# Recurrent scan, attention and product-key expert layer over 256 tokens

A Trainium2 kernel in Tile, and a series of changes to it. Each change is traced through the code, then its result is given.

Weights stream in pieces: `load_piece` fills one of four `raw` slots by DMA, `round_piece` and `rest_pieces` split it into float32r halves `wH` and `wL`, and `go` multiplies them on TensorE into `pj`, `pr` or `pc` PSUM banks. Work that follows a projection is written as Python generators; `step` advances those in `ends` and `tasks` at most once per pass, which fixes the order in which instructions are traced. Operands of the scan pass through the DRAM tiles `D2` and `DV` and come back in `chain`, which walks four chunks and ends in `epilogue`, while `attend` and `attended` handle the attention heads. Tile derives the semaphores from the traced order and gives each tile a slot of its tag at the first write. Keys such as `("M", k)` and `("C", 0)` in `done` keep a generator or the main loop from tracing a read ahead of its writes.

## The inputs

The reference program's inputs, by name, type and shape:

~~~text
x: float32 [1, 256, 2048]
w_in: float32 [1, 2048, 5248]
mu_prev: float32 [1, 3712]
mu_next: float32 [1, 3712]
w0: float32 [1, 2, 1024]
w2: float32 [1, 2, 96, 1024]
a0: float32 [1, 2, 1024]
a2: float32 [1, 2, 96, 1024]
g2: float32 [1, 256, 1024]
k_k: float32 [1, 1024]
k_a: float32 [1, 1024]
r_k: float32 [1, 16, 64]
lnx_w: float32 [1, 1024]
lnx_b: float32 [1, 1024]
q_norm_w: float32 [1, 64]
k_norm_w: float32 [1, 64]
w_out: float32 [1, 2048, 2048]
norm1_w: float32 [1, 2048]
norm2_w: float32 [1, 2048]
w_pq: float32 [1, 2048, 2048]
sub_keys: float32 [1, 8, 2, 128, 128]
u_tab: float32 [1, 16384, 2048]
v_tab: float32 [1, 16384, 2048]
normf_w: float32 [2048]
~~~

## The kernel

This version passes the check below. Parts that the changes do not touch are left out, as marked.

~~~python
import math
import numpy as np
import concourse.bass as bass
import concourse.tile as tile
from concourse import mybir
F = mybir.dt.float32
R = mybir.dt.float32r
BF = mybir.dt.bfloat16
U32 = mybir.dt.uint32
I32 = mybir.dt.int32
AF = mybir.ActivationFunctionType
OP = mybir.AluOpType
AX = mybir.AxisListType
PSUM = bass.MemoryType.PSUM
DRAM = bass.MemoryType.DRAM
PRM = {}
_o = 0
for _n, _w in (("mp", 30), ("mn", 30), ("w0", 16), ("a0", 16), ("kk", 8), ("ka", 8), ("rk", 8),
               ("lw", 8), ("lb", 8), ("qn", 1), ("kn", 1), ("n1", 16), ("n2", 16)):
    PRM[_n] = (_o, _w)
    _o += _w
NPRM = _o
CST = {}
_o = 0
for _n, _w in (("ident", 128), ("ones", 128), ("bones", 128), ("ml", 64), ("mr", 64),
               ("md", 32), ("h01", 2), ("carry", 256), ("iota", 128)):
    CST[_n] = (_o, _w)
    _o += _w
NCST = _o
RAWB = 4
NSB = 26
AHEAD = 3
ROUTE = 21
IRATE = (3, 4)
STEP = 9999
EXPC = float(np.exp(-0.5))
def constants():
    c = np.zeros((128, NCST), np.float32)
    def put(n, v):
        o, w = CST[n]
        c[:, o:o + w] = v.reshape(128, w)
    p = np.arange(128)
    h, l = p // 64, p % 64
    j = np.arange(64)
    put("ident", np.eye(128))
    put("ones", np.ones((128, 128)))
    put("bones", (h[:, None] == h[None]).astype(float))
    put("ml", (l[:, None] < j[None]).astype(float))
    put("mr", (l[:, None] <= j[None]).astype(float))
    put("md", -(l[:, None] % 32 < np.arange(32)[None]).astype(float))
    put("h01", np.stack([l < 32, l >= 32], 1).astype(float))
    put("carry", np.tile((np.arange(256) % 64 != 0).astype(float), (128, 1)))
    rot = np.zeros((128, 128))
    for q in range(128):
        b = q % 32
        if b < 16:
            rot[q + 16, q] = -1.0
        else:
            rot[q - 16, q] = 1.0
    swp = np.zeros((128, 128))
    swp[p, (p + 64) % 128] = 1.0
    t = np.arange(256)
    inv = (np.float32(10000.0) ** (-np.arange(0, 32, 2, dtype=np.float32) / np.float32(32))).astype(np.float32)
    ang = np.zeros((128, 256), np.float32)
    for q in range(128):
        pos = (t // 64 if (q % 64) < 32 else t % 64).astype(np.float32)
        ang[q] = pos * inv[q % 16]
    put("iota", np.tile(np.arange(128.0), (128, 1)))
    return c, np.concatenate([rot, swp, np.cos(ang), np.sin(ang)], 1).astype(np.float32)
def layout(i):
# ... lines 71 to 84 left out
    def put(n, v):
        a, wd = PRM[n]
        prm[:v.shape[0], a:a + wd] = v
# ... lines 88 to 99 left out
    put("qn", np.tile(f("q_norm_w")[0], 2)[:, None])
    put("kn", np.tile(f("k_norm_w")[0], 2)[:, None])
# ... lines 102 to 106 left out
    o["l2"] = np.ascontiguousarray(l2.transpose(2, 1, 0, 3))
    o["g2"] = np.ascontiguousarray(f("g2")[0].reshape(2, 128, 4, 256).transpose(2, 1, 0, 3))
    o["wout"] = np.ascontiguousarray(f("w_out")[0].reshape(16, 128, 16, 128).transpose(2, 1, 0, 3))
    o["wpq"] = np.ascontiguousarray(f("w_pq")[0].reshape(16, 128, 16, 128).transpose(2, 1, 0, 3))
    o["sk"] = np.ascontiguousarray(f("sub_keys")[0].reshape(16, 128, 128).transpose(2, 0, 1))
    o["u"] = np.ascontiguousarray(f("u_tab")[0].reshape(128, 128, 16, 128).transpose(1, 3, 2, 0))
    o["v"] = np.ascontiguousarray(f("v_tab")[0].reshape(128, 16, 8, 4, 512).transpose(1, 3, 0, 2, 4))
    o["nf"] = f("normf_w").reshape(1, 2048)
    return o
class Counted:
    def __init__(self, engine):
        self.engine, self.n = engine, 0
    def __getattr__(self, name):
        f = getattr(self.engine, name)
        def run(*args, **kw):
            size = lambda x: math.prod(x.shape[1:]) if hasattr(x, "shape") else 0
            self.n += 60 + max(map(size, args[:2]))
            return f(*args, **kw)
        return run
def body(tc, a, out, dbg={}):
    nc = tc.nc
    V, S, G, T = Counted(nc.vector), nc.scalar, nc.gpsimd, nc.tensor
    open_pools = []
    def pool(name, bufs=1, space=None, side=None):
        kw = {k: v for k, v in (("space", space), ("side", side)) if v is not None}
        if space is None or space == PSUM:
            kw["reuse_waits"] = "tile"
        c = tc.tile_pool(name=name, bufs=bufs, **kw)
        p = c.__enter__()
        open_pools.append((p, c))
        return p
    def close(*ps_):
        for q in ps_:
            i = [x[0] for x in open_pools].index(q)
            open_pools.pop(i)[1].__exit__(None, None, None)
    def tap(name, t):
        if name in dbg:
            nc.sync.dma_start(dbg[name], t)
    def mm(o, l, r, start=True, stop=True):
        T.matmul(o, l, r, start=start, stop=stop, skip_group_check=True)
    def act(o, i, f=AF.Copy, **kw):
        S.activation(o, i, f, **kw)
    def tt(e, o, x, y, op):
        e.tensor_tensor(o, x, y, op=op)
    const = pool("const")
    cst = const.tile([128, NCST], F)
    prm = const.tile([128, NPRM], F)
    nc.sync.dma_start(prm, a["prm"])
    C = lambda n: cst[:, CST[n][0]:CST[n][0] + CST[n][1]]
    Pm = lambda n, j=0, w=1: prm[:, PRM[n][0] + j:PRM[n][0] + j + w]
    ident, ones, bones = C("ident"), C("ones"), C("bones")
    der = const.tile([128, 30 + 16 + 16 + 8 + 8], F)
# ... lines 159 to 170 left out
    rstdb = const.tile([128, 256], F)
    xtp = pool("xtp", side="right")
    def hole(k, shape, dt=F):
        return (xtp if k < 4 else ldp).tile(shape, dt, name=f"h{k}")
    yp = pool("yp", side="right")
    sgl = yp.tile([128, 2, 256], F)
    def mm3(ps, sH, sL, mH, mL, start, stop):
        mm(ps, sH, mH, start, False)
        mm(ps, sH, mL, False, False)
        mm(ps, sL, mH, False, stop)
    def rsqrt(pool_, o, x, n, scale, add, guard=None):
        w = pool_.tile([128, 4, n], F, name=f"rs{n}")
# ... lines 183 to 187 left out
        for it in range(3):
            tt(V, q, y, y, OP.mult)
            tt(V, q, q, h, OP.mult)
            V.scalar_tensor_tensor(o if it == 2 else y, q, 1.5, y, op0=OP.add, op1=OP.mult)
        if guard is not None:
            V.tensor_scalar(o, o, guard, None, op0=OP.min)
    def spread(p, s):
        for b in range(2):
            T.transpose(p[:, b * 128:(b + 1) * 128], s[:, b], ident)
    pp = pool("pp", 2, PSUM)
    ps = pool("ps", 1, PSUM)
    NB = {"pr": 2, "pt": 1, "pc": 3}
    def bank(tag="pr"):
        return ps.tile([128, 512], F, name=tag, bufs=NB[tag])
    def pj(w=256):
        return pp.tile([128, w], F, name="pj")
    two = lambda p: p.rearrange("p (a b) -> p a b", a=2)
    stp = pool("st2")
    todo, raws, hl = [], {}, {}
    at_ = {"load": 0, "split": 0, "rest": 0, "use": 0}
    def load_piece():
        i = at_["load"]
        raws[i] = stp.tile([128, 8, 128], F, name="raw", bufs=RAWB)
        todo[i][0](raws[i])
        at_["load"] += 1
    def round_piece():
        i = at_["split"]
        H = stp.tile([128, 8, 128], R, name="wH", bufs=AHEAD + 1)
        L = stp.tile([128, 8, 128], R, name="wL", bufs=AHEAD + 1)
        act(H, raws[i])
        hl[i] = (H, L)
        at_["split"] += 1
    def rest_pieces():
        while at_["rest"] < at_["split"]:
            i = at_["rest"]
            H, L = hl[i]
            tt(todo[i][2], L, raws.pop(i), H.bitcast(F), OP.subtract)
            at_["rest"] += 1
    def split_piece():
        round_piece()
        rest_pieces()
    def go(late=False):
        i = at_["use"]
        while at_["load"] < min(len(todo), i + AHEAD + RAWB):
            if at_["load"] >= at_["split"] + RAWB:
                split_piece()
            load_piece()
        while at_["split"] < min(len(todo), i + AHEAD + 1):
            round_piece()
        if not late:
            rest_pieces()
        todo[i][1](*hl.pop(i))
        at_["use"] += 1
    def from_rows(src):
        return lambda raw: nc.sync.dma_start(raw, src)
    tasks, ends = [], []
    def step(late=False):
        now = list(ends)
        ends.clear()
        V.n = 0
        for t in now:
            next(t)
        if late:
            go(True)
        for t in list(tasks):
            tasks.remove(t)
            if next(t, StopIteration) is not StopIteration:
                tasks.append(t)
            if V.n >= STEP:
                break
        tasks[:0] = now
    xp, done, zs, sgl_, tl_ = {}, set(), {}, [], []
    def x_block(n, c, evict):
        def use(H, L):
            if c == 0:
                xp[n] = bank()[:, :256] if n == 24 else pj()
            for k in range(8):
                mm3(xp[n], H[:, k], L[:, k], xS[:, c + k, 0], xS[:, c + k, 1], c + k == 0, c + k == 15)
            if c:
                ends.append(evict(n, xp.pop(n)))
        return from_rows(a["win"][n, :, c:c + 8, :]), use, V
    def shift(n, p, zs):
        z = pools.get("at2", wk).tile([128, 256], F, name="z", bufs=3)
        tt(V, z, p, rstdb, OP.mult)
        act(zs, z, AF.Identity, scale=c0[:, n:n + 1])
        yield
        V.scalar_tensor_tensor(zs[:, 1:], z[:, :-1], Pm("mp", n), zs[:, 1:], op0=OP.mult, op1=OP.add)
        V.scalar_tensor_tensor(zs[:, :-1], z[:, 1:], Pm("mn", n), zs[:, :-1], op0=OP.mult, op1=OP.add)
    def ev_lora(n, p):
        if n == 24:
            tl_.append(wk.tile([128, 4, 256], F, name="tl"))
        t = tl_[0][:, n - 24] if n < 28 else sgl[:, n - 28]
        yield from shift(n, p, t)
        yield
        if n < 26:
            act(t, t, AF.Tanh)
        if n == 27:
            done.add("tl")
        elif n > 27:
            act(t, t, AF.Tanh, scale=0.5)
            G.tensor_scalar(t, t, 0.5, 0.5, op0=OP.mult, op1=OP.add)
            done.add(n)
    def ev_unit(n, p):
        nm, u, i = "rkv"[n // 8], n % 8 // 2, n % 2
        if i == 0:
            zs[nm, u] = wk.tile([128, 2, 256], F, name="z" + nm, bufs=2)
        yield from shift(n, p, zs[nm, u][:, i])
        done.add((n,))
    def ev_attn(n, p):
        g = (n - 30) // 2
        if g not in zA:
            zA[g] = (at if g in (0, 4) else pools["at2"]).tile([128, 2, 256], F, name=f"zA{g}")
        tt(V, zA[g][:, n % 2], p, rstdb, OP.mult)
        done.add((n,))
        yield
    pv2, vA, zA, pools = [], [], {}, {}
    def v_piece(c):
        def use(H, L):
            if c == 0:
                pv2.extend(pj() for _ in range(2))
                vA.append(at.tile([128, 2, 256], F, name="vA"))
            H, L = (t.rearrange("p (a b) n -> p a (b n)", b=2) for t in (H, L))
            for k in range(4):
                kk_ = 4 * c + k
                for b in range(2):
                    s = slice(b * 128, (b + 1) * 128)
                    mm3(pv2[b], xS[:, kk_, 0, s], xS[:, kk_, 1, s], H[:, k], L[:, k], kk_ == 0, kk_ == 15)
            if c == 3:
                for b in range(2):
                    act(vA[0][:, b], pv2[b], AF.Identity, scale=rstd[:, b])
                done.add("V")
        return (lambda raw: nc.sync.dma_start(raw.rearrange("p (a b) n -> p a (b n)", b=2),
                                              a["wv"][:, 4 * c:4 * c + 4, :])), use, V
    def out_attn(n):
        def use(H, L):
            p = pj()
            for k in range(8):
                mm3(p, H[:, k], L[:, k], yS[0][:, 8 + k, 0], yS[0][:, 8 + k, 1], k == 0, k == 7)
            ends.append(add_out([(n, p)]))
        return from_rows(a["wout"][n, :, 8:16, :]), use, V
    def add_out(ps_):
        for n, p in ps_:
            tt(V, x2(n), p, x2(n), OP.add)
        yield
    def two_rows(m, c):
        def load(raw):
            nc.sync.dma_start(raw.rearrange("p (n k) m -> p n k m", n=2),
                              a["wout"][2 * m:2 * m + 2, :, c:c + 4, :].rearrange("n p k m -> p n k m"))
        return load
    def out_scan(m):
        def use(H, L):
            o = []
            for i in range(2):
                p = bank()[:, :256] if i else pj()
                for k in range(4):
                    mm3(p, H[:, 4 * i + k], L[:, 4 * i + k], yS[0][:, k, 0], yS[0][:, k, 1], k == 0, k == 3)
                o.append((2 * m + i, p))
            ends.append(add_out(o))
        return two_rows(m, 0), use, V
    sqs = {}
    def square_sum(n):
        for b in range(2):
            mm(pss[:, b:b + 1], sqs[n][:, b * 128:(b + 1) * 128], ones[:, 0:1], n + b == 3, n == 15)
    def late(m):
        def use(H, L):
            for i in range(2):
                n = 2 * m + i
                p = bank()[:, :256] if n % 2 else pj()
                for k in range(4):
                    mm3(p, H[:, 4 * i + k], L[:, 4 * i + k], yS[0][:, 4 + k, 0], yS[0][:, 4 + k, 1], k == 0, k == 3)
                if n:
                    rest(n - 1)
                tt(V, x2(n), p, x2(n), OP.add)
                act(hh[:, n, 0], x2(n), AF.Copy, scale=Pm("n2", n))
                if n % 4 == 0:
                    sq[0] = s2p.tile([128, 4, 256], F, name="sq", bufs=2)
                act(sq[0][:, n % 4], x2(n), AF.Square)
        return two_rows(m, 4), use, V
    def rest(n):
        V.scalar_tensor_tensor(hh[:, n, 1], x2(n), Pm("n2", n), hh[:, n, 0].bitcast(F), op0=OP.mult, op1=OP.subtract)
        if n % 4 == 3:
            sqs[n] = s2p.tile([128, 256], F, name="sm", bufs=2)
            V.tensor_reduce(sqs[n], sq[0].rearrange("p k t -> p t k"), axis=AX.X, op=OP.add)
    sq = [None]
    LOW = -3.4e38
    qs, qp = {}, {}
    def wide(p, H, L, c):
        for k in range(8):
            mm(p, H[:, k], hh[:, c + k].rearrange("p x t -> p (x t)"), c + k == 0, False)
            mm(p[:, 0:256], L[:, k], hh[:, c + k, 0], False, c + k == 15)
    def query(n, c):
        def use(H, L):
            if c == 0:
                qp[n] = bank() if n % 2 else pj(512)
            wide(qp[n], H, L, c)
            if c:
                p = qp.pop(n)
                qs[n] = s2p.tile([128, 256], F, name="q", bufs=3)
                act(qs[n], p[:, 256:512])
                tt(V, qs[n], p[:, 0:256], qs[n], OP.add)
        return from_rows(a["wpq"][n, :, c:c + 8, :]), use, G
    def top16(vo, io, x, w):
        V.max(vo[:, 0:8], x)
        V.max_index(io[:, 0:8], vo[:, 0:8], x)
        V.match_replace(w, vo[:, 0:8], x, LOW)
        V.max(vo[:, 8:16], w)
        V.max_index(io[:, 8:16], vo[:, 8:16], w)
    scs = {}
    def scores_of(n):
        p = bank("pc").rearrange("p (a b) -> p a b", b=128)
        for b in range(2):
            mm(p[:, b], qs[n][:, b * 128:(b + 1) * 128], skT[:, n])
        scs[n] = skp.tile([128, 2, 128], F, name="sc", bufs=2)
        for b in range(2):
            act(scs[n][:, b], p[:, b], AF.Copy, scale=rstd2[:, b])
    def search(n, b):
        w = skp.tile([128, 128], F, name="mr", bufs=2)
        top16(val[:, b, n], idx[:, b, n], scs[n][:, b], w)
    SX, sp = [], []
    Sb, upp = {}, {}
    def up(i, j, c, eng):
        def use(H, L):
            if c == 0:
                upp[i, j] = bank() if j else pj(512)
            p = upp[i, j]
            wide(p, H, L, c)
            if c:
                if not j:
                    Sb[i] = SX[0][:, i % NSB] if i % NSB < 16 else sp[0].tile([128, 2, 256], F, name="S")
                act(Sb[i][:, j], p[:, 256:512])
                tt(V, Sb[i][:, j], p[:, 0:256], Sb[i][:, j], OP.add)
        return from_rows(a["u"][2 * i + j, :, c:c + 8, :]), use, eng
    pd = {}
    def down(g, dc, e0, eng):
        last = g == 15 and dc == 3
        def part(b, e0, H, L):
            aH, aL = aHL[g]
            t = slice(b * 128, (b + 1) * 128)
            for e in range(2):
                mm3(pd[0][b], aH[:, e0 + e, t], aL[:, e0 + e, t], H[:, e], L[:, e], e0 + e == 0, e0 + e == 7)
        def use(H, L):
            H, L = (t.rearrange("p (e a) b -> p e (a b)", e=2) for t in (H, L))
            if e0 == 0:
                pd[0] = [bank("pc") for _ in range(2)]
            if last and e0 == 4:
                pd[1] = H, L
                return
            for b in range(2):
                if last and e0 == 6:
                    part(b, 4, *pd[1])
                part(b, e0, H, L)
                if e0 == 6:
                    o = acc[:, b, dc * 512:(dc + 1) * 512]
                    tt(V, o, pd[0][b], o, OP.add)
                    if g == 15:
                        finish(b, dc, o)
# ... lines 444 to 450 left out
    NQ = len(todo)
    todo += [x_block(n, c, ev_attn) for n in range(32, 38) for c in (0, 8)]
    todo += [x_block(n, c, ev_lora) for n in (28, 29) for c in (0, 8)]
    NX = len(todo)
    todo += [out_attn(n) for n in range(16)]
    NA = len(todo)
    todo += [out_scan(m) for m in range(8)]
    NO = len(todo)
# ... lines 459 to 473 left out
    xS = actp.tile([128, 16, 2, 256], R, name="xy")
    yB = pool("yB")
    yb = yB.tile([128, 8, 256], F, name="yb")
    pro = pool("pro", side="right")
    xrs = [pro.tile([128, 4, 256], F, name=f"xr{c}") for c in range(4)]
    def tokens(c):
        for k in range(4):
            n = 4 * c + k
            act(xS[:, n, 0], xrs[c][:, k], AF.Copy, scale=Pm("n1", n))
            V.scalar_tensor_tensor(xS[:, n, 1], xrs[c][:, k], Pm("n1", n), xS[:, n, 0].bitcast(F),
                                   op0=OP.mult, op1=OP.subtract)
    def squares(c):
        sq = pro.tile([128, 4, 256], F, name="xq", bufs=2)
        act(sq, xrs[c], AF.Square)
        sm = pro.tile([128, 256], F, name="xs", bufs=4)
        V.tensor_reduce(sm, sq.rearrange("p k t -> p t k"), axis=AX.X, op=OP.add)
        return sm
# ... lines 491 to 503 left out
    rstd = const.tile([128, 2, 1], F)
# ... lines 505 to 527 left out
    step()
    def headsum(pl, sq, s1, scale, add, guard=None, bt="pr"):
        p = bank(bt)[:, :8].rearrange("p (b i h) -> p b i h", b=2, i=2)
        for b in range(2):
            for i in range(2):
                mm(p[:, b, i], sq[:, i, b * 128:(b + 1) * 128], bones[:, 0:128:64], b + i == 0, True)
        rsqrt(pl, s1, p.rearrange("p b i h -> p (b i h)"), 8, scale, add, guard)
    def headspread(s2, s1, bt="pr"):
        p = two(bank(bt))
        for i in range(2):
            for b in range(2):
                T.transpose(p[:, i, b * 128:(b + 1) * 128],
                            s2[:, 4 * b + 2 * i:4 * b + 2 * i + 2].rearrange("p h n -> p (h n)"), ident)
        return p
    def widen(pl, s1, name, bufs=1):
        s2 = pl.tile([128, 8, 64], F, name=name, bufs=bufs)
        act(s2, s1[:, :, None].to_broadcast([128, 8, 64]))
        return s2
    D2 = [dr.tile([4, 128, 4, 8, 64], F, name=f"D{u}") for u in range(4)]
    DV = [dr.tile([4, 128, 4, 64], F, name=f"V{u}") for u in range(4)]
    own = [slice(0, 64), slice(64, 128)]
    oth = own[::-1]
    Ptp = [wk.tile([128, 4, 65], F, name=f"Pt{i}") for i in range(2)]
    for i in range(2):
        V.memset(Ptp[i][:, :, 0:1], 1.0)
    def rev(t, d):
        return t[:, ::-1] if d else t
    c4 = lambda t: t.rearrange("p (c n) -> p c n", n=64)
    bc4 = lambda n, s: C(n)[s, None, :].to_broadcast([C(n)[s].shape[0], 4, C(n).shape[1]])
    ALL = slice(0, 128)
    tri, pcs, kks, ksums, los = {}, {}, {}, {}, {}
    def heads_of(u):
        if u % 2 == 0:
            k = u // 2
            tri[k] = (ldp.tile([128, 32, 32], F, name="L21", bufs=2), ldp.tile([128, 32, 32], F, name="Ld"))
            pcs[k] = ldp.tile([128, 2, 4, 4], F, name="Pc", bufs=2)
        zk = zs["k", u]
        kk = kks[u] = wk.tile([128, 2, 256], F, name="kk", bufs=2)
        kq = ksums[u] = wk.tile([128, 2, 256], F, name="ks", bufs=2)
# ... lines 567 to 570 left out
        s1 = wk.tile([128, 8], F, name="s1")
# ... lines 572 to 578 left out
    def all_heads():
        for u in range(4):
            while not ((9 + 2 * u,) in done and (u < 2 or ("P", u - 2) in done)):
                yield
            yield from heads_of(u)
            yield
    def operands(u, i, d):
# ... lines 586 to 588 left out
        tile_ = lambda shape, n: wk.tile(shape, F, name=f"{n}{i}")
# ... lines 590 to 618 left out
        AK = tile_([128, 4, 3, 64], "AK")
        pk = tile_([128, 4, 7, 64], "pk")
        tt(V, AK[:, :, 0], c4(rev(av, d)), c4(iP), OP.mult)
        tt(V, AK[:, :, 1], c4(rev(kd, d)), c4(iP), OP.mult)
        act(AK[own[1], :, 2], AK[own[1], :, 0])
        tt(V, pk[:, :, 0], c4(rev(kk[:, i], d)), Pt[:, :, 0:64], OP.mult)
        tt(V, pk[:, :, 6], c4(rev(zr[:, i], d)), Pt[:, :, 1:], OP.mult)
        if d:
            tt(V, ksum[:, i], ksum[:, i], kd, OP.add)
# ... lines 628 to 632 left out
        yield
        while turn:
            yield
        turn.add(1)
        vf = vp.rearrange("p c n -> p (c n)")
        p = bank()
        for w in range(4):
            T.transpose(p[:, w * 128:(w + 1) * 128], vf[:, w * 64:w * 64 + 128], ident)
        Ah = [[AK[s, c, h:h + 2].rearrange("p a n -> p (a n)") for h, s in enumerate(own)] for c in range(4)]
        ph = [bank("pc").rearrange("p (c n) -> p c n", c=4) for _ in own]
        for c in range(4):
            for h, s in enumerate(own):
                mm(ph[h][:, c], Ah[c][h], pk[s, c, 0:7:6])
        pa = [bank(t)[:, :256].rearrange("p (c n) -> p c n", c=4) for t in ("pc", "pt")]
        for c in range(4):
            for h, s in enumerate(own):
                T.transpose(pa[h][:, c], Ah[c][h], ident[s, s])
        p = p.rearrange("p (w h n) -> p w h n", w=4, h=2)
        Vm = tile_([128, 4, 64], "Vm")
        for h in range(2):
            act(Vm[oth[h]], p[oth[h], :, h])
        nc.sync.dma_start(DV[u][:, :, ch].rearrange("w p n -> p w n"), Vm)
        yield
        yield
        g = 16 * (u % 2) + 4 * ch
        for h, s in enumerate(own):
            p = ph[h]
            tt(V, pk[oth[h], :, 1], p[oth[h], :, 0:64], bc4("ml", oth[h]), OP.mult)
            tt(V, pk[:, :, 2 + h], p[:, :, 64:128], bc4("mr", ALL), OP.mult)
            act(L21[64 * h:64 * h + 32, g:g + 4], p[64 * h:64 * h + 32, :, 32:64], AF.Copy, scale=-1.0)
            for b in range(2):
                q = slice(64 * h + 32 * b, 64 * h + 32 * b + 32)
                act(Ld[q, :, g:g + 4], p[q, :, 32 * b:32 * b + 32].rearrange("p g t -> p t g"))
        for h in range(2):
            act(pk[:, :, 4 + h], pa[h])
        turn.clear()
        D = D2[u][:, :, ch].rearrange("c p x n -> p c x n")
        nc.sync.dma_start(D[own[0], :, 0:7], pk[own[0]])
        for x, y in ((slice(0, 1), slice(1, 2)), (slice(1, 2), slice(0, 1)), (slice(2, 7), slice(2, 7))):
            nc.sync.dma_start(D[own[1], :, x], pk[own[1], :, y])
        fin[u] = fin.get(u, 0) + 1
    half, turn = set(), set()
    fin = {}
    def operand_tasks():
        last = {}
        for u in range(4):
            while not (("head", u) in done and "tl" in done):
                yield
            for d in range(2):
                los[u, d] = wk.tile([96, 2, 256], F, name=f"lo{d}")
                nc.sync.dma_start(los[u, d], a["l2"][u][:, d::2])
            for d in range(2):
                for i in range(2):
                    while i in last and last[i] not in half:
                        yield
                    last[i] = (u, i, d)
                    tasks.append(operands(u, i, d))
                    for _ in range(3):
                        yield
# ... lines 692 to 727 left out
    def merge(k):
        L21 = tri[k][0]
        T1, T2 = inv[k]
        for j, u in enumerate((2 * k, 2 * k + 1)):
            TT = hole(2, [128, 16, 64])
# ... lines 733 to 758 left out
    def inverses():
        for k in range(2):
            while fin.get(2 * k + 1, 0) < 4:
                yield
            rate = IRATE[k]
            for n, _ in enumerate(inverse(k)):
                if n % rate == rate - 1:
                    yield
            yield
            yield from merge(k)
    rope = at.tile([128, 768], F, name="rope")
    nc.sync.dma_start(rope, a["rope"])
    RP = {"rot": rope[:, 0:128], "swp": rope[:, 128:256], "cos": rope[:, 256:512], "sin": rope[:, 512:768]}
    kW = at.tile([128, 2, 256], F, name="kW")
    c2 = lambda n: RP[n][:, None, :].to_broadcast([128, 2, 256])
    def qk_block(n, w):
        z = zA[n]
        q = at.tile([128, 2, 256], F, name="aq")
# ... lines 777 to 779 left out
        s1 = at.tile([128, 8], F, name="s1")
# ... lines 781 to 788 left out
        q = at.tile([128, 2, 256], F, name="aq")
# ... lines 790 to 808 left out
    def scores(e):
# ... lines 810 to 814 left out
        if hq == 0:
            sms_[g] = at2.tile([128, 2, 4], F, name="sm", bufs=2)
# ... lines 817 to 819 left out
        mx = at2.tile([128, 2], F, name="mx", bufs=2)
        V.tensor_reduce(mx, p, axis=AX.X, op=OP.max)
        V.tensor_scalar(mx, mx, -0.125, None, op0=OP.mult)
        pes[e] = at2.tile([128, 2, 256], F, name="pe", bufs=2)
# ... lines 824 to 826 left out
    def turned(e):
        p = two(bank())
        pe = pes.pop(e)
        for sb in range(2):
            for b in range(2):
                T.transpose(p[:, sb, b * 128:(b + 1) * 128], pe[:, b, sb * 128:(sb + 1) * 128], ident)
        pts[e] = pools["at2"].tile([128, 2, 256], F, name="pt", bufs=2)
        act(pts[e], p)
    def values(e):
        g, hq = divmod(e, 4)
        if hq == 0:
            pys[g] = bank("pt").rearrange("p (b a n) -> p b a n", a=4, n=64)
        py, pt = pys[g], pts.pop(e)
        for b in range(2):
            for sb in range(2):
                mm(py[:, b, hq], pt[:, sb, b * 128:(b + 1) * 128], vA[0][:, sb, g * 64:(g + 1) * 64],
                   sb == 0, sb == 1)
        if hq == 3:
            yA[g] = zA[g].rearrange("p b (a n) -> p b a n", n=64)
            V.reciprocal(sms_[g], sms_[g])
            tt(V, yA[g], py, sms_[g][:, :, :, None].to_broadcast([128, 2, 4, 64]), OP.mult)
    yA = {}
    def attend():
        while not ("at2" in pools and "V" in done and ("qk", 0) in done):
            yield
        for e in range(18):
# ... lines 853 to 857 left out
            if e < 16:
                while ("qk", g) not in done:
                    yield
                scores(e)
            yield
    def attended():
        for g in range(4):
            while not (g in yA and yS):
                yield
            y = yA[g].rearrange("p b a n -> p b (a n)")
            p = two(bank())
            for j in range(2):
                for b in range(2):
                    T.transpose(p[:, j, b * 128:(b + 1) * 128], y[:, b, j * 128:(j + 1) * 128], ident)
            s = slice(8 + 2 * g, 10 + 2 * g)
            act(yS[0][:, s, 0], p)
            tt(V, yS[0][:, s, 1], p, yS[0][:, s, 0].bitcast(F), OP.subtract)
            yield
        done.add("A")
    QD = nc.scalar
    heads8 = [(j, ch, h) for j in range(2) for ch in range(4) for h in range(2)]
    p8 = lambda: bank("pc").rearrange("p (j c n) -> p j c n", j=2, c=4)
    def chunk_load(us, c):
        PK = [pools["ck"].tile([128, 4, 8, 64], F, name="PK", bufs=4) for _ in us]
        VV = pools["ck"].tile([128, 2, 4, 2, 64], F, name="VV", bufs=2)
        for j, u in enumerate(us):
            QD.dma_start(PK[j], D2[u][c])
            for h in range(2):
                QD.dma_start(VV[oth[h], j, :, h], DV[u][(c + h) % 4, oth[h]])
        return PK, VV
    def chain(k):
        us, Pc = (2 * k, 2 * k + 1), pcs[k]
        rwc = pools["rwc"]
        heads = heads8
        y = ldp.tile([128, 32, 32], F, name="L21", bufs=2)
        y = y.rearrange("p (j i a) b -> p j i (a b)", j=2, i=2).rearrange("p j i (c n) -> p j i c n", n=64)
        N = None
        nxt = chunk_load(us, 0)
        yield
        for c in range(4):
            PK, VV = nxt
            if c < 3:
                nxt = chunk_load(us, c + 1)
            pX = p8()
            for j, ch, h in heads:
                r = ALL if c else oth[h]
                mm(pX[own[h], j, ch], PK[j][r, ch, h], VV[r, j, ch, h])
            X = rwc.tile([128, 2, 4, 64], F, name="X")
            act(X, pX)
            yield
            pY = p8()
            if c:
                for j, ch, h in heads:
                    mm(pY[own[h], j, ch], N[own[h], j, ch], PK[j][own[h], ch, 6], j + ch == 0, False)
            pU = p8()
            for j, ch, h in heads:
                mm(pU[own[h], j, ch], PK[j][own[h], ch, 7], X[own[h], j, ch])
            act(VV[own[0], :, :, 0], pU[own[0]], AF.Copy, scale=-1.0)
            V.tensor_scalar(VV[own[1], :, :, 1], pU[own[1]], -1.0, None, op0=OP.mult)
            yield
            if c < 3:
                pN = p8()
                for j, ch, h in heads:
                    mm(pN[own[h], j, ch], PK[j][:, ch, 4 + h], VV[:, j, ch, h])
                N2 = rwc.tile([128, 2, 4, 64], F, name="N", bufs=2)
                pcb = Pc[:, :, :, c:c + 1].to_broadcast([128, 2, 4, 64])
                if c:
                    tt(V, N2, pN, N, OP.add)
                tt(V, N2, N2 if c else pN, pcb, OP.mult)
                N = N2
                for h in range(2):
                    V.tensor_copy(nxt[1][own[h], :, :, h], N[own[h]])
            for j, ch, h in heads:
                mm(pY[own[h], j, ch], VV[:, j, ch, h], PK[j][:, ch, 2 + h], not c, True)
            yf, yw = y[:, :, :, c], y[:, :, :, 3 - c, ::-1]
            if c < 2:
                act(yf, pY[:, :, 0:2])
                act(yw, pY[:, :, 2:4])
            else:
                tt(V, yf, pY[:, :, 0:2], yf, OP.add)
                tt(V, yw, pY[:, :, 2:4], yw, OP.add)
            yield
        yield from close_chain(k, us, y)
    def close_chain(k, us, y):
        es = [epilogue(u, y[:, j].rearrange("p a c n -> p a (c n)")) for j, u in enumerate(us)]
        while k and ("C", 0) not in done:
            yield
        for _ in es[0]:
            next(es[1], None)
            yield
        for _ in es[1]:
            pass
        done.add(("C", k))
    def epilogue(u, y):
        rwc = pools["rwc"]
        j_ = u % 2
        p = bank("pc")
        mm(p, bones, y)
        V.scalar_tensor_tensor(y, two(p), -1.0 / 64, y, op0=OP.mult, op1=OP.add)
        q = rwc.tile([128, 2, 256], F, name=f"g2{j_}")
        act(q, y, AF.Square)
        yield
        s1 = rwc.tile([128, 8], F, name=f"s1{j_}")
        headsum(rwc, q, s1, 1.0 / 64, 64e-5, bt="pc")
        s2 = q.rearrange("p i t -> p (i t)").rearrange("p (g n) -> p g n", n=64)
        act(s2, s1[:, :, None].to_broadcast([128, 8, 64]))
        yield
        tt(V, y, y, headspread(s2, s1, bt="pc"), OP.mult)
        for i in range(2):
            j = 2 * u + i
            act(y[:, i], y[:, i], AF.Identity, scale=Pm("lw", j), bias=Pm("lb", j))
        g2 = rwc.tile([128, 2, 256], F, name=f"g2{j_}")
        nc.sync.dma_start(g2, a["g2"][u])
        yield
        yield
        while not (yS and {28, 29} <= done):
            yield
        p = bank("pc")
        for i in range(2):
            for k in range(2):
                mm(p[:, i * 256:(i + 1) * 256], g2[:, k, i * 128:(i + 1) * 128], sgl[:, k], k == 0, k == 1)
        gt = rwc.tile([128, 2, 256], F, name=f"g2{j_}")
        act(gt, two(p))
        yield
        tt(V, y, y, yb[:, 2 * u:2 * u + 2], OP.add)
        tt(V, y, y, gt, OP.mult)
        s = slice(2 * u, 2 * u + 2)
        act(yS[0][:, s, 0], y)
        tt(V, yS[0][:, s, 1], y, yS[0][:, s, 0].bitcast(F), OP.subtract)
    def chains():
        for k in range(2):
            while not (("M", k) in done and "ck" in pools):
                yield
            yield from chain(k)
    x2T = []
    x2 = lambda n: x2T[n // 4][:, n % 4]
    yS = []
    def reorder():
        while ("P", 3) not in done:
            yield
        close(wk)
        pools["at2"] = pool("at2", side="right")
        pools["rwc"] = pool("rwc", 1)
        pools["ck"] = pool("ck")
        while ("M", 1) not in done:
            yield
        for k in range(4):
            x2T.append(hole(k, [128, 4, 256]))
            nc.sync.dma_start(x2T[k], a["xT"][:, 4 * k:4 * k + 4])
    tasks += [all_heads(), operand_tasks(), bonuses(), inverses(), reorder(), all_qk(), attend(), attended(), chains()]
    slots = 0
    while at_["use"] < NO or ("C", 1) not in done:
        i = at_["use"]
        ok = i < NO
        if i == NX and not yS:
            yS.append(actp.tile([128, 16, 2, 256], R, name="xy"))
        if NX <= i < NA:
            ok = "A" in done and bool(x2T)
        elif NA <= i < NO:
            ok = ("C", 0) in done
        for u in range(2, 4):
            if 8 + 12 * u < i < NX and ("P", u - 2) not in done:
                ok = False
        if NQ < i < NX and "at2" not in pools:
            ok = False
        slots += 1
        if "at2" in pools and i < NX and slots % 2:
            ok = False
        step(ok)
        rest_pieces()
    step()
    close(pools["ck"], pools["rwc"], pools["at2"], at, ldp, yB)
    close(yp)
    accp = pool("accp", side="right")
    hhp = pool("hhp", side="right")
    hh = hhp.tile([128, 16, 2, 256], R, name="hh")
    tk = pool("tk", side="right")
    skp = pool("skp", side="right")
    s2p = pool("s2p", side="right")
    pss = bank("pc")
    skT = skp.tile([128, 16, 128], F, name="skT")
    val = tk.tile([128, 2, 16, 16], F, name="val")
    idx = tk.tile([128, 2, 16, 16], U32, name="idx")
    for m in range(8):
        go()
        if m in (4, 6):
            square_sum(2 * m - 5)
    nc.sync.dma_start(skT, a["sk"])
    rstd2 = const.tile([128, 2, 1], F)
    rb2 = const.tile([128, 256], F, name="rstdb")
    cds, heads = {}, []
    best = tk.tile([128, 2, 8, 16], F, name="best")
    bix = tk.tile([128, 2, 8, 16], U32, name="bix")
    def sums(h, b):
        v, w = val[:, b, 2 * h], val[:, b, 2 * h + 1]
        cd = cds[h, b] = tk.tile([128, 80], F, name="cd", bufs=3)
        act(cd[:, 0:16], w, AF.Identity, bias=v[:, 0:1])
        for i in range(1, 8):
            act(cd[:, 8 + 8 * i:16 + 8 * i], w[:, 0:8], AF.Identity, bias=v[:, i:i + 1])
        act(cd[:, 72:80], v[:, 8:16], AF.Identity, bias=w[:, 0:1])
    def second():
        for h, b in list(cds):
            w = tk.tile([128, 80], F, name="mr2", bufs=2)
            top16(best[:, b, h], bix[:, b, h], cds.pop((h, b)), w)
        if heads:
            sums(*heads.pop(0))
    def find(n, b):
        search(n, b)
        if n % 2:
            heads.append((n // 2, b))
# ... lines 1068 to 1087 left out
    hk = accp.tile([128, 3, 256], F, name="hk")
    ees = [tk.tile([128, 3, 128], F, name="ee", bufs=2) for _ in range(2)]
    acc = accp.tile([128, 2, 2048], F, name="acc")
    SX.append(actp.tile([128, 16, 2, 256], F, name="xy"))
    def turn(b, c):
        p = bank("pc")
        for j in range(4):
            T.transpose(p[:, j * 128:(j + 1) * 128], x2T[c][:, j, b * 128:(b + 1) * 128], ident)
        act(acc[:, b, c * 512:(c + 1) * 512], p)
    def route(b):
# ... lines 1098 to 1101 left out
        gs = tk.tile([128, 8], F, name="gs")
# ... lines 1103 to 1107 left out
        row, col = (tk.tile([128, 128], U32, name=n) for n in ("row", "col"))
        V.tensor_scalar(row, bx, 3, None, op0=OP.logical_shift_right)
        V.tensor_scalar(col, bx, 7, None, op0=OP.bitwise_and)
        mx, i0, g8 = (tk.tile([128, 128], F, name=n) for n in ("mx", "i0", "g8"))
# ... lines 1112 to 1116 left out
        ix = [tk.tile([128, 8, 16], BF, name=f"ix{x}") for x in range(2)]
# ... lines 1118 to 1124 left out
        for x in range(2):
            oh = tk.tile([128, 8, 16, 16], BF, name="oh", bufs=2)
# ... lines 1127 to 1136 left out
    def numbers(b, x):
        exs[b, x] = tk.tile([128, 8, 16, 16], BF, name="ex", bufs=2)
        act(exs[b, x], idx[:, b].rearrange("p (h x) k -> p h x k", x=2)[:, :, x, :, None].to_broadcast([128, 8, 16, 16]))
    def route_end(b):
        p = bank("pc").rearrange("p (a b) -> p a b", b=128)
        for x in range(3):
            T.transpose(p[:, x], ees[b][:, x], ident)
        act(hk[:, :, b * 128:(b + 1) * 128], p[:, 0:3])
    rows = tk.tile([128, 16, 16], BF, name="rows")
    act(rows, C("iota")[:, 0:16, None].to_broadcast([128, 16, 16]))
    shift = tk.tile([128, 3], F, name="shift")
    for i, v in enumerate((-72.0, -1.0, 8.0)):
        G.memset(shift[:, i:i + 1], v)
    def both():
        for b in range(2):
            yield from route(b)
# ... lines 1153 to 1186 left out
    gd = gdr.tile([16, 128, 128, 16], F, name="gd")
    oo, gcs = {}, {}
    def hot(x):
        o1 = gp.tile([128, 4, 128], F, name="o1", bufs=3)
        o2 = gp.tile([128, 4, 128], F, name="o2", bufs=3)
        tt(V, o1, C("iota")[:, None, :].to_broadcast([128, 4, 128]),
           hk[:, 0, 4 * x:4 * x + 4, None].to_broadcast([128, 4, 128]), OP.is_equal)
        for j in range(4):
            V.tensor_scalar(o2[:, j], C("iota"), hk[:, 1, 4 * x + j:4 * x + j + 1], hk[:, 2, 4 * x + j:4 * x + j + 1],
                            op0=OP.is_equal, op1=OP.mult)
        oo[x] = o1, o2
    def gate(x):
        c, q = divmod(x, 4)
        if q == 0:
            gcs[c] = gp.tile([128, 128, 16], F, name="gc", bufs=2)
        o1, o2 = oo.pop(x)
        p = bank("pc").rearrange("p (a b) -> p a b", b=128)
        for j in range(4):
            mm(p[:, j], o1[:, j], o2[:, j])
        act(gcs[c][:, :, 4 * q:4 * q + 4].rearrange("p e t -> p t e"), p)
        if q == 3:
            nc.sync.dma_start(gd[c], gcs.pop(c))
# ... lines 1209 to 1218 left out
    ss = fp.tile([128, 2, 4], F, name="ss")
    nfb = []
    gs, aHL = {}, {}
    def finish(b, c, o):
        fq = sp[0].tile([128, 512], F, name="S")
# ... lines 1224 to 1227 left out
        fo = sp[0].tile([128, 512], F, name="S")
        tt(V, fo, o, nfb[c], OP.mult)
        rf = fp.tile([128, 1], F, name=f"rf{b}")
# ... lines 1231 to 1236 left out
    def gate_load(g):
        gs[g] = [hole(2 * (g % 2) + k, [128, 8, 8, 16]) for k in range(2)]
        for k in range(2):
            nc.sync.dma_start(gs[g][k], gd[8 * k:8 * k + 8, :, 8 * g:8 * g + 8, :].rearrange("c p e t -> p c e t"))
    def norm(g, q):
        tt(V, Sb[4 * g + q], Sb[4 * g + q], rb2[:, None].to_broadcast([128, 2, 256]), OP.mult)
    def gelu(g, q):
        act(Sb[4 * g + q], Sb[4 * g + q], AF.Gelu)
    def weigh(g, q):
        s = Sb[4 * g + q]
        for k in range(2):
            sv = s[:, :, k * 128:(k + 1) * 128].rearrange("p j (c t) -> p j c t", t=16)
            tt(V, sv, sv, gs[g][k][:, :, 2 * q:2 * q + 2].rearrange("p c j t -> p j c t"), OP.mult)
    def round_(g, q):
        if q == 0:
            aHL[g] = [ep.tile([128, 8, 256], R, name=n, bufs=2) for n in ("aH", "aL")]
        act(aHL[g][0][:, 2 * q:2 * q + 2], Sb[4 * g + q])
    def remain(g, q):
        aH, aL = aHL[g]
        tt(V, aL[:, 2 * q:2 * q + 2], Sb.pop(4 * g + q), aH[:, 2 * q:2 * q + 2].bitcast(F), OP.subtract)
# ... lines 1257 to 1289 left out
    for g in range(16):
# ... lines 1291 to 1303 left out
        if g == 10:
            for c in range(4):
                nfb.append(sp[0].tile([128, 512], F, name="S"))
# ... lines 1307 to 1310 left out
def kernel(**inputs):
    import concourse.bacc as bacc
    from concourse.bass_utils import run_bass_kernel_spmd
    arrays = layout(inputs)
    nc = bacc.Bacc("TRN2", target_bir_lowering=False, num_devices=1)
    aps = {n: nc.dram_tensor(n, v.shape, mybir.dt.from_np(v.dtype), kind="ExternalInput").ap()
           for n, v in arrays.items()}
    out = nc.dram_tensor("out", (256, 2048), F, kind="ExternalOutput").ap()
    with tile.TileContext(nc, schedule_with_timeline_sim=True) as tc:
        body(tc, aps, out)
    r = run_bass_kernel_spmd(nc, [arrays], core_ids=[0])
    return r.results[0]["out"].reshape(1, 256, 2048)
~~~

## The check

Each version is built for the chip and then run in the instruction-level simulator with its race detector on. The run must end, and the outputs must be finite and agree with the reference within bounds. A version can fail by a data race (a PSUM bank conflict among them), a semaphore race, a deadlock, NaN or inf, wrong values, a read of memory that it has not written, or a refusal by the build. The simulator fills memory that was never written with NaN and refuses most reads of bytes that still belong to an earlier tile. Tile gives a tile its slot at its first write; tiles of one tag take their slots in the order in which the code first writes them, while other ready work may be reordered; a deadlock over slots is found when the kernel is built.

## Change 1, to the kernel above

This one passes the check and is taken as given; a later change starts from it.

~~~diff
--- before.py
+++ after.py
@@ -32,7 +32,7 @@
 AHEAD = 3
 ROUTE = 21
 IRATE = (3, 4)
-STEP = 9999
+STEP = 2000
 EXPC = float(np.exp(-0.5))
 def constants():
     c = np.zeros((128, NCST), np.float32)
@@ -204,58 +204,42 @@
     two = lambda p: p.rearrange("p (a b) -> p a b", a=2)
     stp = pool("st2")
     todo, raws, hl = [], {}, {}
-    at_ = {"load": 0, "split": 0, "rest": 0, "use": 0}
+    at_ = {"load": 0, "split": 0, "use": 0}
     def load_piece():
         i = at_["load"]
         raws[i] = stp.tile([128, 8, 128], F, name="raw", bufs=RAWB)
         todo[i][0](raws[i])
         at_["load"] += 1
-    def round_piece():
+    def split_piece():
         i = at_["split"]
+        raw = raws.pop(i)
         H = stp.tile([128, 8, 128], R, name="wH", bufs=AHEAD + 1)
         L = stp.tile([128, 8, 128], R, name="wL", bufs=AHEAD + 1)
-        act(H, raws[i])
+        act(H, raw)
+        tt(todo[i][2], L, raw, H.bitcast(F), OP.subtract)
         hl[i] = (H, L)
         at_["split"] += 1
-    def rest_pieces():
-        while at_["rest"] < at_["split"]:
-            i = at_["rest"]
-            H, L = hl[i]
-            tt(todo[i][2], L, raws.pop(i), H.bitcast(F), OP.subtract)
-            at_["rest"] += 1
-    def split_piece():
-        round_piece()
-        rest_pieces()
-    def go(late=False):
+    def go():
         i = at_["use"]
         while at_["load"] < min(len(todo), i + AHEAD + RAWB):
             if at_["load"] >= at_["split"] + RAWB:
                 split_piece()
             load_piece()
         while at_["split"] < min(len(todo), i + AHEAD + 1):
-            round_piece()
-        if not late:
-            rest_pieces()
+            split_piece()
         todo[i][1](*hl.pop(i))
         at_["use"] += 1
     def from_rows(src):
         return lambda raw: nc.sync.dma_start(raw, src)
-    tasks, ends = [], []
-    def step(late=False):
-        now = list(ends)
-        ends.clear()
+    tasks = []
+    def step():
         V.n = 0
-        for t in now:
-            next(t)
-        if late:
-            go(True)
         for t in list(tasks):
             tasks.remove(t)
             if next(t, StopIteration) is not StopIteration:
                 tasks.append(t)
             if V.n >= STEP:
                 break
-        tasks[:0] = now
     xp, done, zs, sgl_, tl_ = {}, set(), {}, [], []
     def x_block(n, c, evict):
         def use(H, L):
@@ -264,10 +248,10 @@
             for k in range(8):
                 mm3(xp[n], H[:, k], L[:, k], xS[:, c + k, 0], xS[:, c + k, 1], c + k == 0, c + k == 15)
             if c:
-                ends.append(evict(n, xp.pop(n)))
+                tasks.append(evict(n, xp.pop(n)))
         return from_rows(a["win"][n, :, c:c + 8, :]), use, V
     def shift(n, p, zs):
-        z = pools.get("at2", wk).tile([128, 256], F, name="z", bufs=3)
+        z = pools.get("at2", wk).tile([128, 256], F, name="z", bufs=2)
         tt(V, z, p, rstdb, OP.mult)
         act(zs, z, AF.Identity, scale=c0[:, n:n + 1])
         yield
@@ -323,7 +307,7 @@
             p = pj()
             for k in range(8):
                 mm3(p, H[:, k], L[:, k], yS[0][:, 8 + k, 0], yS[0][:, 8 + k, 1], k == 0, k == 7)
-            ends.append(add_out([(n, p)]))
+            tasks.append(add_out([(n, p)]))
         return from_rows(a["wout"][n, :, 8:16, :]), use, V
     def add_out(ps_):
         for n, p in ps_:
@@ -338,11 +322,11 @@
         def use(H, L):
             o = []
             for i in range(2):
-                p = bank()[:, :256] if i else pj()
+                p = pj()
                 for k in range(4):
                     mm3(p, H[:, 4 * i + k], L[:, 4 * i + k], yS[0][:, k, 0], yS[0][:, k, 1], k == 0, k == 3)
                 o.append((2 * m + i, p))
-            ends.append(add_out(o))
+            tasks.append(add_out(o))
         return two_rows(m, 0), use, V
     sqs = {}
     def square_sum(n):
@@ -885,6 +869,7 @@
             for h in range(2):
                 QD.dma_start(VV[oth[h], j, :, h], DV[u][(c + h) % 4, oth[h]])
         return PK, VV
+    first = {}
     def chain(k):
         us, Pc = (2 * k, 2 * k + 1), pcs[k]
         rwc = pools["rwc"]
@@ -892,12 +877,14 @@
         y = ldp.tile([128, 32, 32], F, name="L21", bufs=2)
         y = y.rearrange("p (j i a) b -> p j i (a b)", j=2, i=2).rearrange("p j i (c n) -> p j i c n", n=64)
         N = None
-        nxt = chunk_load(us, 0)
+        nxt = first.pop(k) if k in first else chunk_load(us, 0)
         yield
         for c in range(4):
             PK, VV = nxt
             if c < 3:
                 nxt = chunk_load(us, c + 1)
+            elif k == 0 and ("M", 1) in done:
+                first[1] = chunk_load((2, 3), 0)
             pX = p8()
             for j, ch, h in heads:
                 r = ALL if c else oth[h]
@@ -937,11 +924,7 @@
                 tt(V, yf, pY[:, :, 0:2], yf, OP.add)
                 tt(V, yw, pY[:, :, 2:4], yw, OP.add)
             yield
-        yield from close_chain(k, us, y)
-    def close_chain(k, us, y):
         es = [epilogue(u, y[:, j].rearrange("p a c n -> p a (c n)")) for j, u in enumerate(us)]
-        while k and ("C", 0) not in done:
-            yield
         for _ in es[0]:
             next(es[1], None)
             yield
@@ -951,25 +934,22 @@
     def epilogue(u, y):
         rwc = pools["rwc"]
         j_ = u % 2
+        g2 = rwc.tile([128, 2, 256], F, name=f"g2{j_}")
+        nc.sync.dma_start(g2, a["g2"][u])
         p = bank("pc")
         mm(p, bones, y)
         V.scalar_tensor_tensor(y, two(p), -1.0 / 64, y, op0=OP.mult, op1=OP.add)
-        q = rwc.tile([128, 2, 256], F, name=f"g2{j_}")
+        q = rwc.tile([128, 2, 256], F, name="N", bufs=2)
         act(q, y, AF.Square)
         yield
         s1 = rwc.tile([128, 8], F, name=f"s1{j_}")
         headsum(rwc, q, s1, 1.0 / 64, 64e-5, bt="pc")
-        s2 = q.rearrange("p i t -> p (i t)").rearrange("p (g n) -> p g n", n=64)
-        act(s2, s1[:, :, None].to_broadcast([128, 8, 64]))
+        s2 = widen(rwc, s1, "N", 2)
         yield
         tt(V, y, y, headspread(s2, s1, bt="pc"), OP.mult)
         for i in range(2):
             j = 2 * u + i
             act(y[:, i], y[:, i], AF.Identity, scale=Pm("lw", j), bias=Pm("lb", j))
-        g2 = rwc.tile([128, 2, 256], F, name=f"g2{j_}")
-        nc.sync.dma_start(g2, a["g2"][u])
-        yield
-        yield
         while not (yS and {28, 29} <= done):
             yield
         p = bank("pc")
@@ -1023,9 +1003,9 @@
         slots += 1
         if "at2" in pools and i < NX and slots % 2:
             ok = False
-        step(ok)
-        rest_pieces()
-    step()
+        if ok:
+            go()
+        step()
     close(pools["ck"], pools["rwc"], pools["at2"], at, ldp, yB)
     close(yp)
     accp = pool("accp", side="right")
~~~

## Change 2, on top of change 1

~~~diff
--- before.py
+++ after.py
@@ -1,4 +1,3 @@
-import math
 import numpy as np
 import concourse.bass as bass
 import concourse.tile as tile
@@ -32,7 +31,6 @@
 AHEAD = 3
 ROUTE = 21
 IRATE = (3, 4)
-STEP = 2000
 EXPC = float(np.exp(-0.5))
 def constants():
     c = np.zeros((128, NCST), np.float32)
@@ -113,19 +111,9 @@
     o["v"] = np.ascontiguousarray(f("v_tab")[0].reshape(128, 16, 8, 4, 512).transpose(1, 3, 0, 2, 4))
     o["nf"] = f("normf_w").reshape(1, 2048)
     return o
-class Counted:
-    def __init__(self, engine):
-        self.engine, self.n = engine, 0
-    def __getattr__(self, name):
-        f = getattr(self.engine, name)
-        def run(*args, **kw):
-            size = lambda x: math.prod(x.shape[1:]) if hasattr(x, "shape") else 0
-            self.n += 60 + max(map(size, args[:2]))
-            return f(*args, **kw)
-        return run
 def body(tc, a, out, dbg={}):
     nc = tc.nc
-    V, S, G, T = Counted(nc.vector), nc.scalar, nc.gpsimd, nc.tensor
+    V, S, G, T = nc.vector, nc.scalar, nc.gpsimd, nc.tensor
     open_pools = []
     def pool(name, bufs=1, space=None, side=None):
         kw = {k: v for k, v in (("space", space), ("side", side)) if v is not None}
@@ -233,13 +221,9 @@
         return lambda raw: nc.sync.dma_start(raw, src)
     tasks = []
     def step():
-        V.n = 0
         for t in list(tasks):
-            tasks.remove(t)
-            if next(t, StopIteration) is not StopIteration:
-                tasks.append(t)
-            if V.n >= STEP:
-                break
+            if next(t, StopIteration) is StopIteration:
+                tasks.remove(t)
     xp, done, zs, sgl_, tl_ = {}, set(), {}, [], []
     def x_block(n, c, evict):
         def use(H, L):
@@ -869,7 +853,6 @@
             for h in range(2):
                 QD.dma_start(VV[oth[h], j, :, h], DV[u][(c + h) % 4, oth[h]])
         return PK, VV
-    first = {}
     def chain(k):
         us, Pc = (2 * k, 2 * k + 1), pcs[k]
         rwc = pools["rwc"]
@@ -877,14 +860,12 @@
         y = ldp.tile([128, 32, 32], F, name="L21", bufs=2)
         y = y.rearrange("p (j i a) b -> p j i (a b)", j=2, i=2).rearrange("p j i (c n) -> p j i c n", n=64)
         N = None
-        nxt = first.pop(k) if k in first else chunk_load(us, 0)
+        nxt = chunk_load(us, 0)
         yield
         for c in range(4):
             PK, VV = nxt
             if c < 3:
                 nxt = chunk_load(us, c + 1)
-            elif k == 0 and ("M", 1) in done:
-                first[1] = chunk_load((2, 3), 0)
             pX = p8()
             for j, ch, h in heads:
                 r = ALL if c else oth[h]
~~~

The change removes the Counted wrapper and STEP limit, so step() advances every listed task, and removes the early load of the second chain's first chunk. Two things are to be checked: whether step() advances each generator in its copy of tasks once and removes only finished ones, and whether chunk_load(us, 0) in chain reads D2 and DV after their writes.

`step()` walks `list(tasks)`, while `tasks.remove(t)` edits the list itself. Every printed generator uses a bare `yield`, so `next(t, StopIteration) is StopIteration` is true only on exhaustion. An `operands` generator appended in mid-pass is outside the copy and starts in the next pass. `go()` stands before `step()`, so the `add_out` of the last `out_scan` is in the copy: both its adds, for n = 14 and 15, are traced before the loop test can end the loop. Each generator in the copy moves exactly once.

`operands` writes `DV[u]` and `D2[u]` on `nc.sync` and then raises `fin[u]`; `chunk_load` reads them on `nc.scalar`. `chains()` enters `chain(k)` only with `("M", k) in done`, the key that the removed load tested too, so the load for k = 1 stands behind the same gate. Tile makes it wait for the traced DMAs. Its two `PK` tiles and one `VV` reuse the slots of chunk 2 of chain 0, out of four and two, whose matmuls are all traced by then.

Verdict: it passes the check.

Result: the version passed the check.

## Change 3, to the kernel above

~~~diff
--- before.py
+++ after.py
@@ -32,7 +32,7 @@
 AHEAD = 3
 ROUTE = 21
 IRATE = (3, 4)
-STEP = 9999
+STEP = 2000
 EXPC = float(np.exp(-0.5))
 def constants():
     c = np.zeros((128, NCST), np.float32)
@@ -244,12 +244,15 @@
     def step(late=False):
         now = list(ends)
         ends.clear()
+        if late:
+            go(True)
         V.n = 0
         for t in now:
             next(t)
-        if late:
-            go(True)
+        tasks.extend(now)
         for t in list(tasks):
+            if t in now:
+                continue
             tasks.remove(t)
             if next(t, StopIteration) is not StopIteration:
                 tasks.append(t)
@@ -885,6 +888,7 @@
             for h in range(2):
                 QD.dma_start(VV[oth[h], j, :, h], DV[u][(c + h) % 4, oth[h]])
         return PK, VV
+    first = {}
     def chain(k):
         us, Pc = (2 * k, 2 * k + 1), pcs[k]
         rwc = pools["rwc"]
@@ -892,7 +896,7 @@
         y = ldp.tile([128, 32, 32], F, name="L21", bufs=2)
         y = y.rearrange("p (j i a) b -> p j i (a b)", j=2, i=2).rearrange("p j i (c n) -> p j i c n", n=64)
         N = None
-        nxt = chunk_load(us, 0)
+        nxt = first.pop(k) if k in first else chunk_load(us, 0)
         yield
         for c in range(4):
             PK, VV = nxt
@@ -951,6 +955,8 @@
     def epilogue(u, y):
         rwc = pools["rwc"]
         j_ = u % 2
+        g2 = rwc.tile([128, 2, 256], F, name=f"g2{j_}")
+        nc.sync.dma_start(g2, a["g2"][u])
         p = bank("pc")
         mm(p, bones, y)
         V.scalar_tensor_tensor(y, two(p), -1.0 / 64, y, op0=OP.mult, op1=OP.add)
~~~

The change runs go(True) before the pending evictions, appends those generators to tasks, sets STEP to 2000, adds an unfilled first dictionary, and loads g2 also at the start of epilogue. Two things are to be checked: whether the pj and pr slots that go(True) needs can be freed by evictions traced after it, and whether successive g2{j_} tiles hold the slot without overlap.

Each loop step calls `go(True)` at most once and empties `ends`, so `now` holds at most the one generator of the previous piece. Its first half reads its whole PSUM tile, and `for t in now` is not cut by the `STEP` break. At `go(True)` the tiles that `now` leaves unread are therefore at most one `pj` (a `pr` for n = 24), or one `pj` and one `pr` after `out_scan`. Both tags have two slots, so the new piece takes the other one. `v_piece(0)` wants both `pj`: its second tile may wait on TensorE for the eviction on VectorE, which needs no matmul traced later. No circle forms, and the `step()` after the loop runs the last `add_out` if no pass has done so. The line `tasks[:0] = now` still stands, so each eviction is listed twice and may advance twice in a later pass; its own instructions and keys stay in order, and the second entry is removed once it is exhausted.

`g2{j_}` has one slot in `rwc`. Its tiles come in this order: the new load, accessed only by its DMA; `q`, last read by the `headspread` transposes; the second load, read by the gate matmuls; `gt`, read by a `tt`. Each first write is traced after the previous tile's last access, and Tile makes it wait for that access. The matmuls read the second load. `first` stays empty, so `chunk_load(us, 0)` always runs.

Verdict: it passes the check.

Result: the version passed the check.

## Change 4, on top of change 2

~~~diff
--- before.py
+++ after.py
@@ -254,7 +254,6 @@
         elif n > 27:
             act(t, t, AF.Tanh, scale=0.5)
             G.tensor_scalar(t, t, 0.5, 0.5, op0=OP.mult, op1=OP.add)
-            done.add(n)
     def ev_unit(n, p):
         nm, u, i = "rkv"[n // 8], n % 8 // 2, n % 2
         if i == 0:
@@ -611,10 +610,10 @@
         for c in range(4):
             for h, s in enumerate(own):
                 mm(ph[h][:, c], Ah[c][h], pk[s, c, 0:7:6])
-        pa = [bank(t)[:, :256].rearrange("p (c n) -> p c n", c=4) for t in ("pc", "pt")]
+        pa = bank("pt").rearrange("p (c h n) -> p c h n", c=4, h=2)
         for c in range(4):
             for h, s in enumerate(own):
-                T.transpose(pa[h][:, c], Ah[c][h], ident[s, s])
+                T.transpose(pa[:, c, h], Ah[c][h], ident[s, s])
         p = p.rearrange("p (w h n) -> p w h n", w=4, h=2)
         Vm = tile_([128, 4, 64], "Vm")
         for h in range(2):
@@ -631,8 +630,7 @@
             for b in range(2):
                 q = slice(64 * h + 32 * b, 64 * h + 32 * b + 32)
                 act(Ld[q, :, g:g + 4], p[q, :, 32 * b:32 * b + 32].rearrange("p g t -> p t g"))
-        for h in range(2):
-            act(pk[:, :, 4 + h], pa[h])
+        act(pk[:, :, 4:6], pa)
         turn.clear()
         D = D2[u][:, :, ch].rearrange("c p x n -> p c x n")
         nc.sync.dma_start(D[own[0], :, 0:7], pk[own[0]])
@@ -810,7 +808,7 @@
                 mm(py[:, b, hq], pt[:, sb, b * 128:(b + 1) * 128], vA[0][:, sb, g * 64:(g + 1) * 64],
                    sb == 0, sb == 1)
         if hq == 3:
-            yA[g] = zA[g].rearrange("p b (a n) -> p b a n", n=64)
+            yA[g] = pools["at2"].tile([128, 2, 4, 64], F, name="yA")
             V.reciprocal(sms_[g], sms_[g])
             tt(V, yA[g], py, sms_[g][:, :, :, None].to_broadcast([128, 2, 4, 64]), OP.mult)
     yA = {}
@@ -931,8 +929,6 @@
         for i in range(2):
             j = 2 * u + i
             act(y[:, i], y[:, i], AF.Identity, scale=Pm("lw", j), bias=Pm("lb", j))
-        while not (yS and {28, 29} <= done):
-            yield
         p = bank("pc")
         for i in range(2):
             for k in range(2):
@@ -940,6 +936,8 @@
         gt = rwc.tile([128, 2, 256], F, name=f"g2{j_}")
         act(gt, two(p))
         yield
+        while not yS:
+            yield
         tt(V, y, y, yb[:, 2 * u:2 * u + 2], OP.add)
         tt(V, y, y, gt, OP.mult)
         s = slice(2 * u, 2 * u + 2)
~~~

The change puts both pa transposes in one pt bank, gives yA its own at2 tile, and moves the epilogue's wait below the gate matmul, leaving only yS in it. Two things are to be checked: whether sgl is fully written before the epilogue matmul reads it, and whether the single yA slot can be freed by attended() before attend() needs it again.

The gate matmul in `epilogue` reads `sgl`, which `ev_lora` writes for n = 28 and 29. The wait on {28, 29} is gone and `while not yS` stands after `act(gt, two(p))`, so no line puts the writes first. That is a fault, as are two row tiles writing one `pt` bank through `pa`; either would show only in a run, and the build comes first.

`yA` has one slot. `values(3)` fills it with `yA[0]`, which the transposes in `attended()` read once `yS` exists, at use = `NX`. After n = 33 completes `zA[1]`, twelve pieces remain, one per two steps: 24 steps, while `attend()` takes one `e` per step apart from its waits for `("qk", g)`; the last of them before `values(7)`, for `("qk", 2)`, needs only the first four of these pieces and the steps of a `qk_block`. So `values(7)` is traced first, and its `tt` on VectorE waits for the `yA` slot.

That `tt` reads the only `pt` bank, so the matmuls of `values(8)` wait on TensorE, and the transposes that would free `yA[0]` are traced behind them. The circle is closed. The weight subtractions queue behind the same `tt`, so all four `raw` slots stay held.

Verdict: it deadlocks.

Result: the version deadlocked.

~~~text
DeadlockException: Deadlock detected!
Tile yA_5442 (needed by I-5444, InstTensorTensor from kernel.py::138) is waiting for a slot of tag 'yA' (without tag= or offset=, a tile's tag is its name) of pool 'at2' (bufs=1); all of that tag's slots are held by yA_5107.
Tile pt_5465 (needed by I-5466, InstMatmult from kernel.py::134) is waiting for a slot of tag 'pt' (without tag= or offset=, a tile's tag is its name) of pool 'ps' (bufs=1); all of that tag's slots are held by pt_5144.
Tile raw_5570 (needed by I-5571, InstDMACopy from kernel.py::221) is waiting for a slot of tag 'raw' (without tag= or offset=, a tile's tag is its name) of pool 'st2' (bufs=4); all of that tag's slots are held by raw_5323, raw_5366, raw_5408, raw_5486.
If the tiles on a line above must be live at the same time, raise bufs= for their tag or give some of them another tag.
[cut]
~~~

## Change 5, on top of change 2

~~~diff
--- before.py
+++ after.py
@@ -254,7 +254,6 @@
         elif n > 27:
             act(t, t, AF.Tanh, scale=0.5)
             G.tensor_scalar(t, t, 0.5, 0.5, op0=OP.mult, op1=OP.add)
-            done.add(n)
     def ev_unit(n, p):
         nm, u, i = "rkv"[n // 8], n % 8 // 2, n % 2
         if i == 0:
@@ -611,10 +610,10 @@
         for c in range(4):
             for h, s in enumerate(own):
                 mm(ph[h][:, c], Ah[c][h], pk[s, c, 0:7:6])
-        pa = [bank(t)[:, :256].rearrange("p (c n) -> p c n", c=4) for t in ("pc", "pt")]
+        pa = bank("pt").rearrange("p (c h n) -> p c h n", c=4, h=2)
         for c in range(4):
             for h, s in enumerate(own):
-                T.transpose(pa[h][:, c], Ah[c][h], ident[s, s])
+                T.transpose(pa[:, c, h], Ah[c][h], ident[s, s])
         p = p.rearrange("p (w h n) -> p w h n", w=4, h=2)
         Vm = tile_([128, 4, 64], "Vm")
         for h in range(2):
@@ -631,8 +630,7 @@
             for b in range(2):
                 q = slice(64 * h + 32 * b, 64 * h + 32 * b + 32)
                 act(Ld[q, :, g:g + 4], p[q, :, 32 * b:32 * b + 32].rearrange("p g t -> p t g"))
-        for h in range(2):
-            act(pk[:, :, 4 + h], pa[h])
+        act(pk[:, :, 4:6], pa)
         turn.clear()
         D = D2[u][:, :, ch].rearrange("c p x n -> p c x n")
         nc.sync.dma_start(D[own[0], :, 0:7], pk[own[0]])
@@ -931,8 +929,6 @@
         for i in range(2):
             j = 2 * u + i
             act(y[:, i], y[:, i], AF.Identity, scale=Pm("lw", j), bias=Pm("lb", j))
-        while not (yS and {28, 29} <= done):
-            yield
         p = bank("pc")
         for i in range(2):
             for k in range(2):
@@ -940,6 +936,8 @@
         gt = rwc.tile([128, 2, 256], F, name=f"g2{j_}")
         act(gt, two(p))
         yield
+        while not yS:
+            yield
         tt(V, y, y, yb[:, 2 * u:2 * u + 2], OP.add)
         tt(V, y, y, gt, OP.mult)
         s = slice(2 * u, 2 * u + 2)
~~~

The change puts both pa transposes in one pt bank with a single copy to pk, and moves the epilogue's wait below the gate matmul, leaving only yS in it. Two things are to be checked: whether the transposes of both own halves can share the pt bank and land in pk's layout, and whether sgl is fully written before the epilogue matmul reads it.

`pa` is one `bank("pt")` viewed as 4 x 2 x 64, which is 512 fp32 columns, a whole 2 KiB bank. It matches `pk[:, :, 4:6]`, [128, 4, 2, 64], so the single `act` lands every block correctly. `Ah[c][h]` lies on `own[h]`: h = 0 contracts partitions 0-63 and h = 1 partitions 64-127, two row tiles of the array. The eight transposes alternate h, and each writes 64 columns on all 128 partitions of that bank with no wait between them.

The PSUM page of the Trainium skill states that different row tiles cannot write one bank at the same time and that software must keep them apart; the array does run such tiles concurrently. The transpose for c = 0, h = 1 therefore collides with the one for h = 0. The version it starts from gave each h its own bank.

`sgl` is a second fault: no line now holds the gate matmul until `ev_lora` has written n = 28 and 29. The collision is met first, because the chain before `epilogue` consumes the `D2` tiles that `operands` fills after these transposes.

Verdict: it fails with a data race.

Result: the version failed with a data race.

~~~text
PsumBankConflict: PSUM bank conflict (core 0): PE WRITE(pt_1141) and the earlier PE WRITE(pt_1141) both use PSUM bank 2, partitions 0-31, and nothing orders them: the earlier instruction is PE instruction #611 and engine PE is only synchronized with PE instructions through #526. PSUM collision: two Tensor Engine matmuls from different row tiles (stationary operands at SBUF partitions 0 and 64, tiling mode 64x128) write the same PSUM bank quadrant (partitions 0-127 and 0-127) without ordering. The PE array runs different row tiles of one tiling mode concurrently; on trn2 this is NRT error 1004 (PSUM_COLLISION) at 4 or more fp32 columns per matmul and silently wrong sums at 1-2 columns. Order the two with a semaphore wait, or put them on different banks. (neuron-cc's scheduler fences such pairs, in a pass concourse does not run; Tile serializes the accesses to each PSUM bank.)
[cut]
~~~
